# A change to a kernel

A Trainium2 kernel in raw Bass. Each change is traced through the code before it is run; then its result is given, and at the end why.

## The inputs

From the reference program:

~~~python
D_MODEL = 2048
BATCH = 1
SEQ = 256
DEPTH = 1
GRID_W = 64
CTX_LEN = 256
MIX_WIDTH = D_MODEL
DA_HEADS = 8
DA_QK_DIM = 64
DA_V_DIM = 2 * DA_QK_DIM
DA_WIDTH = DA_HEADS * DA_V_DIM
NA_HEADS = 8
NA_HEAD_DIM = 128
NA_WIDTH = NA_HEADS * NA_HEAD_DIM
NA_WIN_ROWS = 8
NA_WIN_COLS = 16
Q_BLOCK = 128
ROPE_BASE = 10000.0
NORM_EPS = 1e-6
SUBLN_EPS = 1e-5
IN_COLS = 4 * DA_WIDTH + 4 * NA_WIDTH
NA_OFF = 4 * DA_WIDTH
CHUNK = 64
D_MIX = D_MODEL
D_CONV = D_MIX // 2
D_MLSTM = D_MIX - D_CONV
CONV_K = 3
M_HEADS = 8
M_HEAD_DIM = D_MLSTM // M_HEADS
D_IN = 3 * D_CONV + 4 * D_MLSTM + 2 * M_HEADS
PEER_HEADS = 8
N_KEYS = 128
N_EXPERTS = N_KEYS * N_KEYS
PEER_TOPK = 16
PEER_QDIM = 256
PEER_HALF = PEER_QDIM // 2
PEER_BLOCK = 128
ALPHA = (2 * DEPTH) ** 0.25
BETA = (8 * DEPTH) ** -0.25
LN_EPS = 1e-5
_drawn_inputs = setup_inputs
def setup_inputs(seed=0):
    out = dict(first_inputs(seed))
    for name, value in second_inputs(seed + 1).items():
        if name != "x":
            out[name + "_2"] = value
    return out
def setup_inputs(seed=0):
    import zlib
    import numpy as np
    out = dict(_drawn_inputs(seed))
    spreads = {}
    factors = {'norm_g': 8.0,
     'b_mod': 3.572,
     'lam_q1': 8.0,
     'lam_k1': 8.0,
     'lam_q2': 3.851,
     'lam_k2': 8.0,
     'subln_g': 8.0,
     'rpb': 8.0,
     'ln_in_b_2': 4.67,
     'conv_b_2': 8.0,
     'mh_norm_g_2': 5.159,
     'ln1_b_2': 5.065,
     'ln2_b_2': 5.616}
    for name, (base, spread) in spreads.items():
        noise = np.random.default_rng([zlib.crc32(name.encode()), seed]).standard_normal(out[name].shape)
        drawn = base * np.exp(spread * noise) if base else spread * noise
        out[name] = __import__('jax').numpy.asarray(drawn.astype(out[name].dtype))
    for name, factor in factors.items():
        out[name] = (out[name] * factor).astype(out[name].dtype)
    return out
~~~

## The kernel

This version passes the check below. Parts that the changes do not touch are left out, as marked.

~~~python
import concourse.bass as bass
from concourse import mybir
from contextlib import ExitStack, contextmanager
T = 256
D = 2048
P = 128
KT = D // P
TT = T // P
WA = 1024
HEADS = 8
SLAB = 1024
LAMBDA_INIT = 0.2
# ... lines 13 to 18 left out
NRAW = 4
# ... lines 20 to 24 left out
def loop(eng, count, step=1):
    with eng.Fori(0, count // step) as i:
        yield i * step if step > 1 else i
def peer_block_kernel(nc, io):
    F, R = mybir.dt.float32, mybir.dt.float32r
# ... lines 30 to 52 left out
    with ctx:
# ... lines 54 to 56 left out
        w_hi = [keep(f"w_hi{i}", [P, SLAB], R) for i in range(2)]
        w_lo = [keep(f"w_lo{i}", [P, SLAB], R) for i in range(2)]
        raw_ready = [lasting_sem(f"raw_ready{i}") for i in range(NRAW)]
        hi_ready = lasting_sem("hi_ready")
        lo_ready = lasting_sem("lo_ready")
        multiplied = lasting_sem("multiplied")
        HALVES = [slice(0, SLAB // 2), slice(SLAB // 2, SLAB)]
        def halves(reg, m):
            return 2 * m if reg is None else reg * 2 + 2 * m
        def past(reg, n, scale=1):
            return n if reg is None else (reg if scale == 1 else reg * scale) + n
        def pairs(eng, before, body, items=2 * HEADS):
# ... lines 69 to 75 left out
        def wait_multiplied(eng, reg, n):
            eng.wait_ge(multiplied, halves(reg, n) + 4)
# ... lines 78 to 98 left out
        def round_slab(act, reg, m):
            raw_wait(act, (reg, m))
            for x, half in enumerate(HALVES):
                act.wait_ge(multiplied, halves(reg, m) + (x + 1))
                act.activation(w_hi[m % 2][:, half], raw[:, m % NRAW, half], ACT.Copy).then_inc(hi_ready, 1)
        def split_slab(dve, reg, m):
            for x, half in enumerate(HALVES):
                dve.wait_ge(hi_ready, halves(reg, m) + (x + 1))
                dve.tensor_tensor(w_lo[m % 2][:, half], raw[:, m % NRAW, half], w_hi[m % 2][:, half].bitcast(F),
                                  ALU.subtract).then_inc(lo_ready, 1)
# ... lines 109 to 114 left out
        def feature_slab(pe, out, reg, m, half, x_hi, x_lo, cols):
            for k in range(8):
                if k % 4 == 0:
                    pe.wait_ge(lo_ready, halves(reg, m) + (k // 4 + 1))
                c = slice(k * P, (k + 1) * P)
                kk = 8 * half + k
                last = mm3(pe, out, (w_hi[m % 2][:, c], w_lo[m % 2][:, c]),
                           (x_hi[:, kk, cols], x_lo[:, kk, cols]), kk == 0, kk == KT - 1)
                if k % 4 == 3:
                    last.then_inc(multiplied, 1)
        def token_slab(pe, outs, reg, m, g, x_hi, x_lo):
            for k in range(2):
                pe.wait_ge(lo_ready, halves(reg, m) + (k + 1))
                c = slice(k * 512, (k + 1) * 512)
                kk = 2 * g + k
# ... lines 130 to 133 left out
                last.then_inc(multiplied, 1)
        PS = ctx.enter_context(nc.psum_tensor("PS", [P, 8, 512], F))
# ... lines 136 to 145 left out
        def small_load(eng, dst, src):
            eng.dma_start(dst, src).then_inc(small, 16)
# ... lines 148 to 178 left out
        def transpose_z(pe, src, b, z_tr, from_act, from_dve):
            if b >= 4:
                pe.wait_ge(from_dve if b % 2 else from_act, b // 2 - 1)
# ... lines 182 to 185 left out
            last.then_inc(z_tr, 1)
        def first_products(pe, out, src, m, x_hi, x_lo, z_tr, from_act, from_dve, parted):
            for b in range(5):
                transpose_z(pe, src, b, z_tr, from_act, from_dve)
            for b in range(KT // 2):
                half, k0 = b // 4, 2 * b % 8
                pe.wait_ge(parted, b + 1)
                if k0 % 4 == 0:
                    pe.wait_ge(lo_ready, 2 * (m + half) + (k0 // 4 + 1))
                for k in (k0, k0 + 1):
                    c = slice(k * P, (k + 1) * P)
                    kk = 8 * half + k
                    last = mm3(pe, out, (w_hi[(m + half) % 2][:, c], w_lo[(m + half) % 2][:, c]),
                               (x_hi[:, kk, :], x_lo[:, kk, :]), kk == 0, kk == KT - 1)
                if k0 % 4 == 2:
                    last.then_inc(multiplied, 1)
                if b < 3:
                    transpose_z(pe, src, b + 5, z_tr, from_act, from_dve)
        def affine_act(act, b, y, g, z_tr, parted, from_act):
            act.wait_ge(z_tr, b + 1)
            if b >= 4:
                act.wait_ge(parted, b - 3)
            for k in range(2):
                kk = 2 * b + k
                i = act.activation(y[:, b % 4, k, :], PS[:, BANKS[b % 4], k * T:(k + 1) * T], ACT.Identity,
                                   bias=lnc[:, g + 1, kk:kk + 1], scale=lnc[:, g, kk:kk + 1])
            i.then_inc(from_act, 1)
        def affine_dve(dve, b, y, g, z_tr, parted, from_dve):
            dve.wait_ge(z_tr, b + 1)
            if b >= 4:
                dve.wait_ge(parted, b - 3)
            for k in range(2):
                kk = 2 * b + k
                i = dve.tensor_scalar(y[:, b % 4, k, :], PS[:, BANKS[b % 4], k * T:(k + 1) * T],
                                      lnc[:, g, kk:kk + 1], lnc[:, g + 1, kk:kk + 1], ALU.mult, ALU.add)
            i.then_inc(from_dve, 1)
        def head_act(act, y, g, x_hi, m, z_tr, from_act, from_dve, head_hi, parted):
            def hi(b):
                act.wait_ge(from_dve if b % 2 else from_act, b // 2 + 1)
                act.activation(x_hi[:, 2 * b:2 * b + 2, :], y[:, b % 4, :, :], ACT.Copy).then_inc(head_hi, 1)
# ... lines 226 to 236 left out
        def head_dve(dve, y, g, x_hi, x_lo, m, z_tr, from_dve, head_hi, parted):
            def lo(b):
                dve.wait_ge(head_hi, b + 1)
                dve.tensor_tensor(x_lo[:, 2 * b:2 * b + 2, :], y[:, b % 4, :, :], x_hi[:, 2 * b:2 * b + 2, :].bitcast(F),
                                  ALU.subtract).then_inc(parted, 1)
# ... lines 242 to 253 left out
        def last_pair(pe, outs, m, x_hi, x_lo, first_tile):
            for t in range(TT):
                tok = slice(t * P, (t + 1) * P)
                for g in (6, 7):
                    n = m + g - 6
                    for k in range(2):
                        if t == 0:
                            pe.wait_ge(lo_ready, 2 * n + k + 1)
                        kk = 2 * g + k
# ... lines 263 to 265 left out
                        if t:
                            last.then_inc(multiplied, 1)
# ... lines 268 to 276 left out
        def finish_piece(dve, hz, n, par, par_in, made):
            x, t, c = n // 8, n // 4 % 2, n % 4
            if n == 0:
                dve.wait_ge(par_in[0], par_in[1])
# ... lines 281 to 290 left out
        with ExitStack() as first:
            def buf(name, shape, dt=F, where=first):
                return where.enter_context(nc.sbuf_tensor(name, shape, dt))
# ... lines 294 to 309 left out
            def opening(q_sb, k_sb, v_sb, g_sb, at, ph):
# ... lines 311 to 360 left out
                with stage() as blk:
# ... lines 362 to 402 left out
                    def _(pe):
                        pe.sem_inc(multiplied, 4 + 2 * N_MOD)
                        pe.wait_ge(ident_in, 16)
                        for g in range(16):
# ... lines 407 to 411 left out
                            for k in range(4):
                                kk = 4 * q4 + k
# ... lines 414 to 482 left out
                    def _(act):
# ... lines 484 to 487 left out
                        def turn_out(g):
                            t, q4 = g // 4, g % 4
                            act.wait_ge(tr, g + 1)
                            act.activation(xT[:, 4 * q4:4 * q4 + 4, t * P:(t + 1) * P],
                                           PS[:, g % 6, :].rearrange("p (k c) -> p k c", k=4), ACT.Copy).then_inc(tr_out, 1)
# ... lines 493 to 504 left out
                        def key_round(k):
# ... lines 506 to 508 left out
                            for half in HALF_KEYS:
                                act.activation(w_hi[k % 2][:, half], wk_raw[:, k % 3, half], ACT.Copy).then_inc(key_hi, 1)
                        def row_copy(k):
# ... lines 512 to 514 left out
                            act.activation(srow[:, k % 2, :], PS[:, 6 + k % 2, 0:T], ACT.Copy).then_inc(row_out, 1)
                        def rounded(k):
                            act.wait_ge(affine, k + 1)
                            act.activation(x_hi[:, k, :], xT[:, k, :], ACT.Copy).then_inc(x_round, 1)
# ... lines 519 to 532 left out
                        def key_copy(n, at):
# ... lines 534 to 538 left out
                            act.activation(staged_k[:, n % KB, :], PS[:, at, 0:T], ACT.Copy).then_inc(k_staged, 1)
# ... lines 540 to 542 left out
                        for n in range(HEADS):
# ... lines 544 to 550 left out
                            act.activation(staged_q[:, n % 4, :], PS[:, 6 + n % 2, 0:T], ACT.Copy).then_inc(q_staged, 1)
# ... lines 552 to 567 left out
                    def _(dve):
# ... lines 569 to 602 left out
                        def modulate(k):
# ... lines 604 to 611 left out
                            for w in range(2):
                                part = xT[:, k, w * T:(w + 1) * T]
# ... lines 614 to 645 left out
                        def rope(x):
                            is_key, n = TURNS[x]
                            src = staged_k[:, n % KB, :] if is_key else staged_q[:, n % 4, :]
                            dst = (k_sb if is_key else q_sb)[:, n, 0:T]
# ... lines 650 to 655 left out
                            dve.tensor_tensor(dst, roped[:, x % 2, 0, :], roped[:, x % 2, 1, :], ALU.add).then_inc(turned, 1)
                        dve.sem_inc(lo_ready, 2 * N_MOD)
# ... lines 658 to 677 left out
            def weigh_a(dve, step, g, mean, root):
                part = (1.0 - LAMBDA_INIT) ** 2
# ... lines 680 to 698 left out
            def project(q_a, k_a, v_a, q_sb, k_sb, v_sb, g_sb, ph):
# ... lines 700 to 706 left out
                acc_free, copied, mean, root, gate_mm, gate_out = (
# ... lines 708 to 715 left out
                with stage() as blk:
# ... lines 717 to 737 left out
                    def _(act):
                        act.sem_inc(acc_free, 2)
# ... lines 740 to 748 left out
                        def turned(e):
# ... lines 750 to 752 left out
                            act.activation(atT[:, e % 2, :], PS[:, TURN_BANK, :], ACT.Copy).then_inc(attnT_sb, 1)
# ... lines 754 to 760 left out
                        for i in range(ITEMS):
                            dst, width = (q_sb, T) if i < HEADS else (k_sb, 2 * T)
# ... lines 763 to 771 left out
                            act.activation(dst[:, i % HEADS, :], PS[:, i % 2, 0:width], ACT.Copy).then_inc(acc_free, 1)
# ... lines 773 to 841 left out
                    def _(pe):
# ... lines 843 to 868 left out
                        for i in range(ITEMS):
                            cols = slice(0, T) if i < HEADS else slice(0, 2 * T)
                            pe.wait_ge(acc_free, i + 1)
# ... lines 872 to 878 left out
                        for part, nt in ((2, 4), (3, 2)):
                            for c in range(2):
                                m1 = m0 + 16 * part + 8 * c
                                if part == 2 and c == 1:
                                    pe.wait_ge(acc_free, 18)
# ... lines 884 to 897 left out
            def attend_b(q_sb, k_sb, v_sb, g_sb, bias, ph):
# ... lines 899 to 906 left out
                with stage() as blk:
                    @blk.gpsimd
                    def _(pool):
                        clear_last_stage(pool)
                        def stage_head(reg, n):
                            pool.tensor_copy(qs[:, n % 2, :], q_sb[:, past(reg, n), :]).then_inc(head_in, 1)
# ... lines 913 to 919 left out
                    def _(pe):
                        def score(reg, e):
                            w, t = e // 2 % 2, e % 2
                            first_head = reg is None and e < 2
                            if t == 0 and not first_head:
                                pe.wait_ge(head_in, past(reg, e // 2 + 1))
                            if e >= 2:
                                pe.wait_ge(biased, past(reg, e - 1, 2))
# ... lines 928 to 934 left out
                        def item(reg, e):
                            t = e % 2
                            pe.wait_ge(exps, past(reg, e + 1, 2))
# ... lines 938 to 942 left out
                            pe.wait_ge(attnT_sb, past(reg, e + 1, 2))
                            pe.wait_ge(o_out, past(reg, e + 1, 2))
# ... lines 945 to 952 left out
                    def _(dve):
                        def add_bias(reg, e):
                            t = e % 2
                            dve.wait_ge(scores, past(reg, e + 1, 2))
# ... lines 957 to 959 left out
                            dve.wait_ge(biased, past(reg, e + 1, 2))
                            dve.tensor_reduce(sm[:, t, 0:1], sc[:, t, :], X, ALU.max, negate=True).then_inc(mx, 1)
                        def item(reg, e):
                            t = e % 2
                            dve.wait_ge(exps, past(reg, e + 1, 2))
                            dve.wait_ge(o_out, past(reg, e + 1, 2))
# ... lines 966 to 973 left out
                    def _(act):
                        act.preload_act_table(ACT.Exp)
                        def exponential(reg, e):
                            t = e % 2
                            act.wait_ge(mx, past(reg, e + 1, 2))
                            act.activation(at_[:, t, :], sc[:, t, :], ACT.Exp, bias=sm[:, t, 0:1],
                                           accum_out=sm[:, t, 1:2]).then_inc(exps, 1)
                        def head_out(reg, e):
                            t = e % 2
                            act.wait_ge(pv, past(reg, e + 1, 2))
                            act.wait_ge(recips, past(reg, e + 1, 2))
# ... lines 985 to 988 left out
                        def item(reg, e):
                            t = e % 2
                            act.wait_ge(attnT, past(reg, e + 1, 2))
                            act.activation(atT[:, t, :], PS[:, 4 + t, :], ACT.Copy).then_inc(attnT_sb, 1)
# ... lines 993 to 1005 left out
            with ExitStack() as ph:
# ... lines 1007 to 1016 left out
                gate_b = nc.alloc_sbuf_tensor_at("gate_b", [P, D], F, offset=q_at + (4 * WA + TT * HEADS * T) * 4)
                bias_in, blank = sem("bias_in"), sem("blank")
                g_late = nc.alloc_sbuf_tensor_at("g_b", [P, TT, WA], F, offset=nc.sbuf_base)
# ... lines 1020 to 1025 left out
            with ExitStack() as ph:
                oc_hi = buf("oc_hi", [P, KT, T], R, ph)
                oc_lo = buf("oc_lo", [P, KT, T], R, ph)
# ... lines 1029 to 1037 left out
                with stage() as blk:
# ... lines 1039 to 1051 left out
                    def _(pe):
                        both = [o_a, o_b]
                        def turn(b):
# ... lines 1055 to 1057 left out
                            for k in range(2):
                                for t in range(TT):
                                    kk = 2 * b + k
                                    src = both[kk // 8][:, t, (kk % 8) * P:(kk % 8 + 1) * P]
# ... lines 1062 to 1077 left out
                    def _(act):
                        def turned(b):
                            act.wait_ge(tr, b + 1)
                            act.activation(oc_hi[:, 2 * b:2 * b + 2, :], PS[:, b % 4, :].rearrange("p (k t) -> p k t", k=2),
                                           ACT.Copy).then_inc(rnd, 1)
# ... lines 1083 to 1093 left out
                        for i in range(N_OUT - 1):
                            round_slab(act, None, m0 + i + 1)
# ... lines 1096 to 1101 left out
                        round_slab(act, None, m0 + N_OUT)
# ... lines 1103 to 1111 left out
                    def _(dve):
# ... lines 1113 to 1142 left out
                        for i in range(N_OUT - 1):
                            split_slab(dve, None, m0 + i + 1)
# ... lines 1145 to 1184 left out
                        scale_of(dve, step, 1).then_inc(scaled, 1)
                        dve.wait_ge(scaled, 2)
                        z_dve(dve, h_buf, 1, slice(0, D // 2))
        second = ExitStack()
        ctx.enter_context(second)
        def buf2(name, shape, dt=F, where=second):
            return where.enter_context(nc.sbuf_tensor(name, shape, dt))
# ... lines 1192 to 1202 stand in the diff
        o2 = buf2("o2", [P, TT, WA])
        hm_at = nc.sbuf_base
        hm = buf2("hm", [P, TT, HEADS, P])
        y_in = nc.alloc_sbuf_tensor_at("y_in", [P, 4, 2, T], F, offset=hm_at)
        par = [nc.alloc_sbuf_tensor_at(f"parb{i}", [P, D], F, offset=mix_at + i * D * 4) for i in range(2)]
        mh_g = buf2("mh_g", [P, WA])
        row = buf2("row", [HEADS, 8, T])
        neg = buf2("neg", [HEADS, HEADS, T])
        a_sb, c_sb = (buf2(x, [P, 2, T]) for x in ("a_sb", "c_sb"))
        yc = buf2("yc", [P, 2, 2, T])
        ee = buf2("ee", [P, 2, 3, P])
        ss = buf2("ss2", [P, 2, 3, P])
        z = buf2("z", [P, 2, T + 2])
        num = buf2("num", [P, 2, TT, P + 1])
        v2 = buf2("v2", [P, TT, HEADS, P + 1])
        gates = buf2("gates", [P, TT, 16])
        bg = buf2("bg", [P, 16])
        cv = buf2("cv", [P, 4, HEADS])
        lg = buf2("lg", [P, TT, 5, HEADS])
        colb = buf2("colb", [P, TT, 2, HEADS])
        den = buf2("den", [P, 2, 3, TT])
# ... lines 1224 to 1232 stand in the diff
        (a_copied, c_copied, zed, conved, mixed_hi, mixed, scores, tri, exps, wts, nums, num_sb, hms, asked_c, given_c, recip_c,
         scaled, tr_c, rnd_c, cp_c) = (
            sem(x + "_3") for x in ("a_copied", "c_copied", "zed", "conved", "mixed_hi", "mixed", "scores", "tri", "exps", "wts",
                                    "nums", "num_sb", "hms", "asked_c", "given_c", "recip_c", "scaled", "tr_c", "rnd_c", "cp_c"))
        ln_in, h_made, resid, asked, given, scaled_t, first_tile = (
            sem(x + "_4") for x in ("ln_in", "h_made", "resid", "asked", "given", "scaled_t", "first_tile"))
        m0 = base["in2"]
# ... lines 1240 to 1244 left out
        with stage() as blk:
# ... lines 1246 to 1252 left out
            def _(pool):
                clear_last_stage(pool)
                pool.dma_start(cv[:, :, :].rearrange("p a b -> p (a b)"), io["conv_cols"]).then_inc(par_in, 16)
                pool.dma_start(wg[:, :, :].rearrange("p a b -> p (a b)"), io["w_gate_cols"]).then_inc(par_in, 16)
                pool.dma_start(bg[:, :], bcast(io["b_gate"])).then_inc(par_in, 16)
                pool.dma_start(eye8[:, :], io["consts"][0:HEADS, C_EYE8:C_EYE8 + HEADS]).then_inc(par_in, 16)
                pool.dma_start(mh_g[:, :], bcast(io["mh_g"])).then_inc(par_in, 16)
# ... lines 1260 to 1262 left out
                pool.memset(v2[:, :, :, P:P + 1], 1.0).then_inc(zeroed, 1)
                pool.wait_ge(par_in, 80)
                pool.wait_ge(vo_free, 4)
                for e in range(HEADS):
                    if e:
                        pool.wait_ge(scores, e + 1)
                    o = o2[:, :, e * P:(e + 1) * P]
                    pool.tensor_tensor(o, o, mh_g[:, None, e * P:(e + 1) * P].broadcast_to([P, TT, P]), ALU.mult).then_inc(o_gate, 1)
                    pool.wait_ge(mixed_hi, e + 1)
                    pool.tensor_tensor(mix_lo[:, e, :], yc[:, e % 2, 1, :], mix_hi[:, e, :].bitcast(F), ALU.subtract)\
                        .then_inc(mixed, 1)
# ... lines 1274 to 1286 stand in the diff
                    tok = slice(t * P, (t + 1) * P)
                    for k in range(KT):
                        at = t * 32
                        def both():
                            return pe.matmul(PS[:, 6, at:at + 32], h_hi[:, k, tok], wg_parts[:, k, :], start=(k == 0),
                                             stop=(k == KT - 1))
                        if k == 0:
                            both()
                        pe.matmul(PS[:, 6, at:at + 16], h_lo[:, k, tok], wg_hi[:, k, :], start=False, stop=False)
                        if k:
                            last = both()
                last.then_inc(gates_done, 1)
                for c in range(4):
                    if c >= 2:
                        pe.wait_ge(vo_free, c - 1)
                    for g in range(8):
                        token_slab(pe, [PS[:, 2 * (c % 2) + t, :] for t in range(TT)], None, m0 + 32 + 8 * c + g, g, h_hi, h_lo)
                        if (c, g) == (0, 4):
                            pe.wait_ge(g_dve, 1)
                            pe.wait_ge(acc_free, 2 * HEADS + 2)
# ... lines 1307 to 1310 left out
                        if (c, g) == (1, 4):
                            pe.wait_ge(g_em, 1)
                            pe.wait_ge(par_in, 80)
# ... lines 1314 to 1320 left out
                def score(e):
                    w = e % 2
                    if e == 0:
                        pe.wait_ge(vo_free, 4)
                    if e >= 2:
                        pe.wait_ge(wts, e - 1)
                    q, k = q2[:, e, :], k2[:, e, :]
# ... lines 1328 to 1340 left out
                for e in range(HEADS):
                    for part, freed in enumerate((a_copied, c_copied, zed)):
                        if e:
                            pe.wait_ge(freed, e)
                        for half in range(2):
                            feature_slab(pe, PS[:, 5 + part, 0:T], None, mc + 6 * e + 2 * part + half, half, h_hi, h_lo, slice(0, T))
                            if (part, half) == (0, 1):
# ... lines 1348 to 1373 left out
                                pe.wait_ge(cp_c, b - 1)
                            for k in range(2):
                                for t in range(TT):
                                    last = pe.transpose(PS[:, 6 + b % 2, (2 * k + t) * P:(2 * k + t + 1) * P],
                                                        hm[:, t, 2 * b + k, :], ident)
                            last.then_inc(tr_c, 1)
            @blk.scalar
# ... lines 1381 to 1402 stand in the diff
                        i = 8 * c + g
                        round_slab(act, None, m0 + 32 + i + 1)
                        if i == 1:
                            act.wait_ge(g_abs, 1)
                            act.activation(lg[:, :, 2, :], lg[:, :, 1, :], ACT.Exp).then_inc(g_exp, 1)
                            act.wait_ge(g_exp, 1)
                            act.activation(lg[:, :, 3, :], lg[:, :, 2, :], ACT.Ln, bias=cst[:, C_ONES:C_ONES + 1]).then_inc(g_ln, 1)
                        if i == 6:
                            act.wait_ge(g_tr, 1)
                            act.activation(row[:, 0:2, :], PS[0:HEADS, 7, :].rearrange("p (a t) -> p a t", a=2), ACT.Copy)\
# ... lines 1413 to 1416 left out
                        if i == 14:
                            act.wait_ge(g_trb, 1)
                            act.activation(colb[:, :, :, :].rearrange("p t a h -> p (t a h)"), PS[:, 7, 0:32], ACT.Copy)\
                               .then_inc(g_col, 1)
                    wait_multiplied(act, None, m0 + 32 + 8 * c + 8)
                    if c < 2:
                        act.wait_ge(zeroed, 1)
                    for t in range(TT):
                        if c < 2:
                            i = act.activation(v2[:, t, 4 * c:4 * c + 4, 0:P],
                                               PS[:, 2 * (c % 2) + t, :].rearrange("p (h e) -> p h e", h=4), ACT.Copy)
                        else:
                            i = act.activation(o2[:, t, (c - 2) * 512:(c - 1) * 512], PS[:, 2 * (c % 2) + t, :], ACT.Sigmoid)
                    i.then_inc(vo_free, 1)
                act.preload_act_table(ACT.Exp)
                def a_copy(e):
# ... lines 1433 to 1435 left out
                    act.activation(a_sb[:, e % 2, :], PS[:, 5, 0:T], ACT.Copy).then_inc(a_copied, 1)
                def c_copy(e):
# ... lines 1438 to 1440 left out
                    act.activation(c_sb[:, e % 2, :], PS[:, 6, 0:T], ACT.Copy).then_inc(c_copied, 1)
# ... lines 1442 to 1448 left out
                def num_copy(e):
# ... lines 1450 to 1452 left out
                    act.activation(num[:, e % 2, :, :], PS[:, 4, 0:2 * (P + 1)].rearrange("p (t e) -> p t e", t=2),
                                   ACT.Copy).then_inc(num_sb, 1)
                def mix_round(e):
                    act.wait_ge(conved, e + 1)
                    act.activation(mix_hi[:, e, :], yc[:, e % 2, 1, :], ACT.Copy).then_inc(mixed_hi, 1)
                act.wait_ge(h_made, 16)
                for e in range(HEADS):
                    for s in range(6):
                        round_slab(act, None, mc + 6 * e + s + 1)
# ... lines 1462 to 1471 left out
                for i in range(N_OUT2):
                    round_slab(act, None, mo + i + 1)
# ... lines 1474 to 1480 left out
                    if i == 6:
                        act.wait_ge(recip_c, 1)
                        for h in range(HEADS):
                            n = HEADS + h
                            act.activation(hm[:, 1, h, :], hm[:, 1, h, :], ACT.Copy, scale=hv[:, n, 4:5]).then_inc(scaled, 1)
                    if 8 <= i < 12:
                        b = i - 8
                        act.wait_ge(tr_c, b + 1)
                        act.activation(mix_hi[:, 8 + 2 * b:10 + 2 * b, :], PS[:, 6 + b % 2, :].rearrange("p (k t) -> p k t", k=2),
                                       ACT.Copy).then_inc(rnd_c, 1)
# ... lines 1491 to 1498 left out
                z_act(act, zb, 1, slice(D // 2, D))
            @blk.vector
            def _(dve):
                step = chain(dve, "dve_in2")
                head_dve(dve, y_in, 0, h_hi, h_lo, m0, z_tr, from_dve, head_hi, parted)
                for s in range(1, NRAW):
                    split_slab(dve, None, m0 + s + 1)
# ... lines 1506 to 1519 stand in the diff
                        step(x)
                        for t in range(TT):
                            x = dve.tensor_tensor(gates[:, t, :], gates[:, t, :], PS[:, 6, t * 32 + 16:t * 32 + 32], ALU.add)
                        step(x)
                        step(dve.tensor_scalar(lg[:, :, 1, :], gf, -1.0, None, ALU.mult))
                        step(dve.tensor_tensor(lg[:, :, 1, :], lg[:, :, 1, :], gf, ALU.min))
                        dve.tensor_copy(lg[:, :, 0, :], gi).then_inc(g_abs, 1)
# ... lines 1527 to 1541 left out
                    if 16 <= i < 20:
                        if i == 16:
                            dve.wait_ge(par_in, 80)
# ... lines 1545 to 1552 left out
                def conv_first(e):
                    u = e % 2
                    y, t = yc[:, u, 0, :], taps(e)
# ... lines 1556 to 1560 left out
                def conv_second(e):
                    u = e % 2
                    y, t = yc[:, u, 0, :], taps(e)
                    step(dve.scalar_tensor_tensor(y, z[:, u, 1:T + 1], t[1], y, ALU.mult, ALU.add))
                    step(dve.scalar_tensor_tensor(y, z[:, u, 0:T], t[0], y, ALU.mult, ALU.add))
                def conv_third(e):
# ... lines 1567 to 1569 left out
                    dve.tensor_tensor(yc[:, e % 2, 1, :], yc[:, e % 2, 0, :], a_sb[:, e % 2, :], ALU.mult).then_inc(conved, 1)
# ... lines 1571 to 1605 left out
                for e in range(HEADS):
                    for s in range(6):
                        split_slab(dve, None, mc + 6 * e + s + 1)
# ... lines 1609 to 1634 left out
                for i in range(N_OUT2):
                    if i < N_OUT2 - 1:
                        split_slab(dve, None, mo + i + 1)
# ... lines 1638 to 1680 left out
        def buf3(name, shape, dt=F, where=top):
            return where.enter_context(nc.sbuf_tensor(name, shape, dt))
        GB = 2
        pick_at = nc.sbuf_base
        pick = buf3("pick", [P, 4, 2 * T])
        hT = top.enter_context(ExitStack())
        h_hi_at = nc.sbuf_base
        h_both = buf3("h2", [P, KT, 2, T], R, hT)
        h_hi, h_lo = h_both[:, :, 0, :], h_both[:, :, 1, :]
        wt_at = nc.sbuf_base
# ... lines 1691 to 1705 left out
        with ExitStack() as ph:
# ... lines 1707 to 1725 left out
            z_tr, from_act, from_dve, head_hi, parted, ln_out, h_made, keys_in, q_free, s_done, s_free, tk_q = (
                sem(x + "_5") for x in ("z_tr", "from_act", "from_dve", "head_hi", "parted", "ln_out", "h_made", "keys_in", "q_free",
                                        "s_done", "s_free", "tk_q"))
            q0 = base["wq"]
            tk, sh, g_exp, g_ready, scattered, acc_free = (
                sem(x + "_u") for x in ("tk", "sh", "g_exp", "g_ready", "scattered", "acc_free"))
# ... lines 1732 to 1736 left out
            low_out, gelued = (sem(x + "_u") for x in ("low_out", "gelued"))
            part = pick[:, GB:2 * GB, :].rearrange("p a (b t) -> p (a b) t", b=2)
# ... lines 1739 to 1743 left out
            def round_half(act, m, x, done):
                raw_wait(act, (None, m))
                act.wait_ge(multiplied, done)
                act.activation(w_hi[m % 2][:, HALVES[x]], raw[:, m % NRAW, HALVES[x]], ACT.Copy).then_inc(hi_ready, 1)
            def split_half(dve, m, x, rounded):
                dve.wait_ge(hi_ready, rounded)
                dve.tensor_tensor(w_lo[m % 2][:, HALVES[x]], raw[:, m % NRAW, HALVES[x]], w_hi[m % 2][:, HALVES[x]].bitcast(F),
                                  ALU.subtract).then_inc(lo_ready, 1)
# ... lines 1752 to 1754 left out
            with stage() as blk:
# ... lines 1756 to 1770 left out
                def _(pool):
# ... lines 1772 to 1781 left out
                    def weigh(reg, n):
# ... lines 1783 to 1785 left out
                        pool.wait_ge(g_in[b], past(reg, 16 * (n // (2 * GB) + 1), 8 // GB))
# ... lines 1787 to 1793 left out
                    pool.wait_ge(acc_free, JW + 2)
# ... lines 1795 to 1816 left out
                def _(pe):
                    def query(reg, n):
                        r2 = None if reg is None else reg * 2
# ... lines 1820 to 1838 left out
                    def experts(reg, j):
                        pe.wait_ge(acc_free, j + 1 if reg is None else reg + (j + 1))
                        r2 = None if reg is None else reg * 2
                        for half in range(2):
                            feature_slab(pe, PS[:, 6 + j % 2, 0:T], r2, m0 + 2 * j + half, half, h_hi, h_lo, slice(0, T))
                    def experts_wide(reg, j):
                        pe.wait_ge(acc_free, past(reg, j + 1))
                        r2 = None if reg is None else reg * 2
                        for half in range(2):
                            m = m0 + 2 * j + half
                            for k in range(8):
                                if k % 4 == 0:
                                    pe.wait_ge(lo_ready, halves(r2, m) + (k // 4 + 1))
                                c = slice(k * P, (k + 1) * P)
                                kk = 8 * half + k
# ... lines 1854 to 1857 left out
                                if k % 4 == 3:
                                    last.then_inc(multiplied, 1)
# ... lines 1860 to 1865 left out
                    def expert_slab(j, m, n, a, first, last_one):
                        if a == 0:
                            pe.wait_ge(wj_split, past(j, n + 1))
                        for c in range(2):
                            pe.wait_ge(lo_ready, halves(None if j is None else j * 2, m) + (c + 1))
# ... lines 1871 to 1875 left out
                            last.then_inc(multiplied, 1)
                    expert_slab(None, v0, 0, 0, True, False)
                    pe.wait_ge(acc_free, N_KEYS + 2)
# ... lines 1879 to 1885 left out
                    for q in range(4):
                        for n in range(N_KEYS - 2, N_KEYS):
# ... lines 1888 to 1890 left out
                            pe.wait_ge(lo_ready, 2 * m + q % 2 + 1 if q < 2 else 2 * (v0 + N_V - 2) + 2 * (q - 2) + i + 1)
# ... lines 1892 to 1896 left out
                            last.then_inc(multiplied, 1)
                def round_weights(act, j, u):
                    n = past(j, u)
                    act.wait_ge(weighed, past(j, u // 2 * 2 + 2))
                    if j is not None or u:
                        wait_multiplied(act, None if j is None else j * 2, v0 - 2 + 2 * u)
                    act.activation(wj_hi[u % 2][:, :], wt[:, n, :], ACT.Copy).then_inc(wj_round, 1)
                def rest_weights(dve, j, u):
                    n = past(j, u)
                    dve.wait_ge(wj_round, past(j, u + 1))
                    dve.tensor_tensor(wj_lo[u % 2][:, :], wt[:, n, :], wj_hi[u % 2][:, :].bitcast(F), ALU.subtract).then_inc(wj_split, 1)
                @blk.scalar
                def _(act):
# ... lines 1910 to 1913 left out
                    act.activation(qp[:, 0, :], PS[:, 6, 0:T], ACT.Copy).then_inc(q_free, 1)
                    def query(reg, n):
                        r2 = None if reg is None else reg * 2
                        for s in range(2):
                            round_slab(act, r2, q0 + 2 * n + s + 1)
                        wait_multiplied(act, r2, q0 + 2 * n + 2)
                        act.activation(qp[:, n % 2, :], PS[:, 2 + n % 2, 0:T], ACT.Copy).then_inc(q_free, 1)
# ... lines 1921 to 1935 left out
                    def experts(reg, j, b=None):
                        r2 = None if reg is None else reg * 2
                        round_two(r2, j, b)
                        wait_multiplied(act, r2, m0 + 2 * j + 2)
                        act.activation(wt[:, j if reg is None else reg + j, :], PS[:, 6 + j % 2, 0:T], ACT.Gelu).then_inc(acc_free, 1)
# ... lines 1941 to 1945 left out
                    act.sem_inc(acc_free, 2)
# ... lines 1947 to 1951 left out
                    def wide(reg, j, b=None):
                        r2 = None if reg is None else reg * 2
# ... lines 1954 to 1957 left out
                        wait_multiplied(act, r2, m0 + 2 * j + 2)
                        act.wait_ge(acc_free, past(reg, j + 1))
                        if b is not None:
                            act.wait_ge(g_ready, b + 1)
                        act.activation(part[:, j % 2, :], PS[:, 6 + j % 2, T:2 * T], ACT.Copy).then_inc(low_out, 1)
                    def gelu(reg, j):
                        act.wait_ge(acc_free, past(reg, j + 3))
                        act.activation(wt[:, past(reg, j), :], part[:, 2 + j % 2, :], ACT.Gelu).then_inc(gelued, 1)
# ... lines 1966 to 1998 left out
                def _(dve):
# ... lines 2000 to 2004 left out
                    def rank(reg, n):
                        r2 = None if reg is None else reg * 2
# ... lines 2007 to 2033 left out
                    def picks(reg, h):
# ... lines 2035 to 2037 left out
                        def written(k):
                            dve.wait_ge(tk, past(reg, h * per + k + 1, per))
# ... lines 2040 to 2113 left out
                    def add_low(reg, j):
                        dve.wait_ge(low_out, past(reg, j - JW + 1))
                        dve.wait_ge(gelued, past(reg, j - 1))
                        dve.tensor_tensor(part[:, 2 + j % 2, :], PS[:, 6 + j % 2, 0:T], part[:, j % 2, :], ALU.add).then_inc(acc_free, 1)
# ... lines 2118 to 2156 left out
                    def residual(q):
                        dve.wait_ge(multiplied, LAST + 2 * q + 2)
# ... lines 2159 to 2231 left out
    half = lambda o: np.concatenate([feature_slabs(w_in[:, o:o + 2 * WA]), token_slabs(w_in[:, o + 2 * WA:o + 4 * WA])])
# ... lines 2233 to 2276 left out
~~~

## The check

Each version is built for the chip and then run in the instruction-level simulator with its race detector on. The run must end, and the outputs must be finite and agree with the reference within bounds. A version can fail by a data race, a semaphore race, a deadlock, NaN or inf, wrong values, a read of memory that it has not written, or a refusal by the build. The simulator fills memory that was never written with NaN and refuses most reads of bytes that still belong to an earlier tile.

## Change 1, to the kernel above

~~~diff
--- before.py
+++ after.py
@@ -1192,11 +1192,15 @@
         mix_at = nc.sbuf_base
         mix_hi = buf2("mix_hi", [P, KT, T], R)
         mix_lo = buf2("mix_lo", [P, KT, T], R)
+        h_at = nc.sbuf_base
         h_hi = buf2("h_hi", [P, KT, T], R)
         h_lo = buf2("h_lo", [P, KT, T], R)
+        h_pair = nc.alloc_sbuf_tensor_at("h_pair", [P, 2, KT, T], R, offset=h_at)
         zb = nc.alloc_sbuf_tensor_at("zb", [P, TT, D], F, offset=nc.sbuf_base)
+        qk_at = nc.sbuf_base
         q2 = buf2("q2", [P, HEADS, T])
         k2 = buf2("k2", [P, HEADS, T])
+        qk2 = nc.alloc_sbuf_tensor_at("qk2", [P, 2 * HEADS, T], F, offset=qk_at)
         wg_parts = buf2("wg_parts", [P, KT, 32], R)
         wg_hi, wg_lo = wg_parts[:, :, 0:16], wg_parts[:, :, 16:32]
         wg = buf2("wg", [P, KT, 16])
@@ -1224,9 +1228,9 @@
         eye8 = buf2("eye8", [HEADS, HEADS])
         st = buf2("st", [P, TT, HEADS, 6])
         hv = buf2("hv", [P, TT * HEADS, 6])
-        (z_tr, from_act, from_dve, head_hi, parted, par_in, wg_round, wg_split, gates_done, zeroed, acc_free, vo_free) = (
+        (z_tr, from_act, from_dve, head_hi, parted, par_in, wg_round, wg_split, gates_done, zeroed, acc_free, vo_free, low_out) = (
             sem(x + "_2") for x in ("z_tr", "from_act", "from_dve", "head_hi", "parted", "par_in", "wg_round", "wg_split",
-                                    "gates_done", "zeroed", "acc_free", "vo_free"))
+                                    "gates_done", "zeroed", "acc_free", "vo_free", "low_out"))
         (g_abs, g_exp, g_ln, g_dve, g_tr, g_rows, g_b, g_em, g_trb, g_col, o_gate, neg_made) = (
             sem(x + "_3") for x in ("g_abs", "g_exp", "g_ln", "g_dve", "g_tr", "g_rows", "g_b", "g_em", "g_trb", "g_col",
                                     "o_gate", "neg_made"))
@@ -1274,13 +1278,23 @@
             @blk.tensor
             def _(pe):
                 first_products(pe, PS[:, 6, 0:T], h_buf, m0, h_hi, h_lo, z_tr, from_act, from_dve, parted)
+                def both_parts(reg, u, m, half):
+                    for k in range(8):
+                        if k % 4 == 0:
+                            pe.wait_ge(lo_ready, halves(reg, m) + (k // 4 + 1))
+                        c = slice(k * P, (k + 1) * P)
+                        kk = 8 * half + k
+                        pe.matmul(PS[:, 6 + u, :], w_hi[m % 2][:, c], h_pair[:, :, kk, :], start=(kk == 0), stop=False)
+                        last = pe.matmul(PS[:, 6 + u, 0:T], w_lo[m % 2][:, c], h_hi[:, kk, :], start=False, stop=(kk == KT - 1))
+                        if k % 4 == 3:
+                            last.then_inc(multiplied, 1)
                 for half in range(2):
-                    feature_slab(pe, PS[:, 7, 0:T], None, m0 + 2 + half, half, h_hi, h_lo, slice(0, T))
+                    both_parts(None, 1, m0 + 2 + half, half)
                 with loop(pe, 2 * HEADS - 2, 2) as j:
                     for u in range(2):
                         pe.wait_ge(acc_free, j + (u + 3))
                         for half in range(2):
-                            feature_slab(pe, PS[:, 6 + u, 0:T], j * 2, m0 + 4 + 2 * u + half, half, h_hi, h_lo, slice(0, T))
+                            both_parts(j * 2, u, m0 + 4 + 2 * u + half, half)
                 pe.wait_ge(acc_free, 2 * HEADS + 1)
                 pe.wait_ge(wg_split, 1)
                 for t in range(TT):
@@ -1381,22 +1395,22 @@
             def _(act):
                 head_act(act, y_in, 0, h_hi, m0, z_tr, from_act, from_dve, head_hi, parted)
                 act.sem_inc(acc_free, 2)
-                def query_key(reg, dst, n, part, u, rounds=(0, 1)):
+                def query_key(reg, n, u):
                     r2 = None if reg is None else reg * 2
-                    for s in rounds:
-                        round_slab(act, r2, m0 + 16 * part + 2 * n + s + 1)
-                    wait_multiplied(act, r2, m0 + 16 * part + 2 * n + 2)
-                    act.activation(dst[:, past(reg, n), :], PS[:, 6 + u, 0:T], ACT.Copy).then_inc(acc_free, 1)
-                query_key(None, q2, 0, 0, 0, (1,))
-                query_key(None, q2, 1, 0, 1)
+                    for s in range(2):
+                        round_slab(act, r2, m0 + 2 * n + s + 1)
+                    wait_multiplied(act, r2, m0 + 2 * n + 2)
+                    act.wait_ge(acc_free, past(reg, n + 1))
+                    act.activation(yc[:, 0, u, :], PS[:, 6 + u, T:2 * T], ACT.Copy).then_inc(low_out, 1)
+                round_slab(act, None, m0 + 2)
+                wait_multiplied(act, None, m0 + 2)
+                act.activation(q2[:, 0, :], PS[:, 6, 0:T], ACT.Copy).then_inc(acc_free, 1)
+                query_key(None, 1, 1)
                 act.wait_ge(par_in, 80)
                 act.activation(wg_hi[:, :, :], wg[:, :, :], ACT.Copy).then_inc(wg_round, 1)
-                with loop(act, HEADS - 2, 2) as j:
+                with loop(act, 2 * HEADS - 2, 2) as j:
                     for u in range(2):
-                        query_key(j, q2, 2 + u, 0, u)
-                with loop(act, HEADS, 2) as j:
-                    for u in range(2):
-                        query_key(j, k2, u, 1, u)
+                        query_key(j, 2 + u, u)
                 act.preload_act_table_set("natural_log_exp_and_others")
                 for c in range(4):
                     for g in range(8):
@@ -1506,14 +1520,20 @@
                 dve.wait_ge(wg_round, 1)
                 dve.tensor_tensor(wg_lo[:, :, :], wg[:, :, :], wg_hi[:, :, :].bitcast(F), ALU.subtract).then_inc(wg_split, 1)
                 dve.wait_ge(zeroed, 1)
-                with loop(dve, 32 - NRAW, NRAW) as i:
+                def sum_parts(reg, n):
+                    dve.wait_ge(low_out, past(reg, n))
+                    dve.tensor_tensor(qk2[:, past(reg, n), :], PS[:, 6 + n % 2, 0:T], yc[:, 0, n % 2, :], ALU.add).then_inc(acc_free, 1)
+                with loop(dve, 2 * HEADS - 2, 2) as j:
                     for s in range(NRAW):
-                        split_slab(dve, i, m0 + NRAW + s + 1)
+                        split_slab(dve, j * 2, m0 + NRAW + s + 1)
+                        if s % 2 == 0:
+                            sum_parts(j, s // 2 + 1)
                 gi, gf = gates[:, :, 0:HEADS], gates[:, :, HEADS:16]
                 one = row[:, 7, :]
                 for i in range(32):
                     split_slab(dve, None, m0 + 32 + i + 1)
                     if i == 0:
+                        sum_parts(None, 2 * HEADS - 1)
                         dve.wait_ge(gates_done, 1)
                         for t in range(TT):
                             x = dve.tensor_tensor(gates[:, t, :], PS[:, 6, t * 32:t * 32 + 16], bg[:, :], ALU.add)
~~~

### Trace

1. Hunks in order.
   - Hunk 1: `h_pair` [P, 2, KT, T] is laid at `h_at` over `h_hi`/`h_lo`, and `qk2` [P, 16, T] at `qk_at` over `q2`/`k2`.
   - Hunk 2: new semaphore `low_out`.
   - Hunk 3 (PE): `both_parts` replaces `feature_slab` for items 1..15, banks 6/7, full 512 columns.
   - Hunk 4 (ACT): `query_key` copies columns T:2T into `yc[:, 0, u, :]` and raises `low_out`. Item 0 is still copied whole to `q2[:, 0, :]`.
   - Hunk 5 (DVE): `sum_parts` adds bank columns 0:T and `yc` into `qk2`, and raises `acc_free`. The split loop now steps j by 2 up to 14, and item 15 is summed at i == 0.

2. Layout. `h_hi` is 16*256*4 = 16384 bytes per partition and `h_lo` follows it at once. `h_pair[:, 0, kk, :]` is at kk*1024 and `h_pair[:, 1, kk, :]` at 16384 + kk*1024, exactly `h_hi[:, kk]` and `h_lo[:, kk]`. `q2` is 8192 bytes, so `qk2[:, 8 + e]` is `k2[:, e]`. Both aliases allocate nothing of their own, and their sizes are multiples of 32, so no padding gap opens between neighbours. `zb` keeps its address, which equals `qk_at`.

3. Arithmetic. The old three products are hi·hi, hi·lo and lo·hi. Now `w_hi` times the pair puts W_hi·x_hi in 0:T and W_hi·x_lo in T:2T, and `w_lo` times `h_hi` adds into 0:T. Adding the two halves gives the same three terms. The moving operand has 2*256 = 512 columns and the output one bank, 2 KiB, which is the limit in the Trainium skill's PSUM page. Partition comes from dim 0 alone, and the later dims step inside the row.

4. Written bits. At kk == 0 the wide matmul has `start=True`, clearing the bank and writing all 512 columns. The narrow one with `start=False` then finds its bits set and adds. For kk 1..15 both add. Is the missing stop on T:2T harmful? The wide one always has `stop=False`, and only 0:T sees `stop=True`. The PSUM page says `last_mm` behaves as 0x0 and that a synchronised read in the middle of a group is allowed. Whether the builder or simulator has a stricter view is not printed. The gates code puts its wide product last so that it carries the stop, which leaves a small doubt, but no printed rule makes this a fault.

5. Bank 7 at item 1. Could z-transposes still be in it? `first_products` waits `parted` up to 8. `parted` follows `head_hi`, which follows the reads out of PSUM by `affine_act`/`affine_dve`, so all are evacuated before `both_parts(None, 1, ...)`. The same wait covers `h_lo` being complete.

6. `acc_free` values. ACT adds 2, then item 0 makes 3. `sum_parts` of item n makes n+3. PE for item n = j+u+2 waits j+u+3 = n+1, the value after item n-2 is freed: n=2 waits 3, n=3 waits 4 (sum 1), n=9 waits 10 (sum 7), n=15 waits 16 (sum 13). The gates wait 17 = sum 14, freeing bank 6. PE at (0, 4) waits 18 = sum 15, freeing bank 7.

7. Can two incrementers meet one wait in different ways? Value 3 must come from ACT item 0. DVE's first increment waits `low_out` 1, which is raised by a later ACT activation. ScalarE's queue is strict FIFO per the Trainium skill's TensorE page, so item 0's increment precedes it. Later increments are all DVE's. The suspicion closes on `dve.wait_ge(low_out, past(reg, n))`.

8. `yc` slots. Item n writes `yc[:, 0, n % 2]` after `act.wait_ge(acc_free, past(reg, n + 1))`. For n=3 that is 4, meaning sum 1 has read slot 1. For n=2 it is 3, and slot 0 had no previous use. For n=15 it is 16, meaning sum 13. The loop uses `query_key(j, 2 + u, u)`, so the wait is j+3+u, matching. Later, `conv_first` and the multiply reuse `yc`. They are DVE writes behind DVE's own sums, with ACT writes ordered by `low_out`. Between sum 15 and the convolution stand 38 slabs and several chained waits.

9. Bank collision. ACT reads T:2T of the bank and DVE reads 0:T of the same bank. DVE starts only after `low_out` n, raised when ACT's read of that bank is complete. ACT's next read is of the other bank, and its read of this bank again waits through `multiplied` for PE item n+2, which waits for sum n. PE works meanwhile in the other bank. At gates time PE writes bank 6 while sum 15 reads bank 7. No overlap is found.

10. Slab counts. ACT: item 0 rounds m0+2, item 1 rounds m0+3 and m0+4, and loop item n rounds m0+2n+1 and m0+2n+2. The last is n=15 with m0+31 and m0+32. Then `round_slab(act, None, m0 + 32 + i + 1)` starts at m0+33. DVE: slabs to m0+4 before the loop, then m0+5+2j+s, 5..8 at j=0, 17..20 at j=6 and 29..32 at j=12, then m0+33. With `j * 2` a multiple of 4, the static `m % 2` and `m % NRAW` stay right. `both_parts` gives two `multiplied` per slab, as `feature_slab` does.

11. Items summed. s=0 gives n=j+1 and s=2 gives n=j+2: 1, 2 at j=0, 7, 8 at j=6, 13, 14 at j=12, and 15 at i == 0. The static parity 6 + n % 2 holds since j is even.

12. Deadlock? Sum n sits after split m0+2n+3 and before split m0+2n+4. Split 2n+3 needs its round in ACT's item n+1, first half of the work. That needs slab 2n+1 multiplied and ACT past item n. PE item n needs sum n-2, already done before split 2n. ACT item n needs the same sum. Split 2n+4 needs slab 2n+2 multiplied, which is PE item n+1 needing sum n-1, already done. At the end, split m0+33 needs slab m0+31 (item 15, needing sum 13), then sum 15 needs `low_out` 15, then `gates_done`. PE gates need 17, reached by sum 14. No cycle.

13. Readers of q and k. `score` reads `q2`/`k2`, now written by DVE through `qk2`. The wait `pe.wait_ge(acc_free, 2 * HEADS + 2)` at (0, 4) needs all 18 increments, so every sum has completed before `score(0)`. The bytes are the same under another name, as `y_in` over `hm` already is. A name-based refusal is not shown.

14. Legality. `sum_parts` has one PSUM input and one SBUF input, so the one-PSUM-input rule holds and fp32 is written to SBUF. The ACT copy is fp32 PSUM to SBUF. The `low_out_2` name differs from `low_out_u`.

15. Weighing. The riskiest new access is the reuse of `yc` and the shared bank read between ACT and DVE. It is closed by `act.wait_ge(acc_free, past(reg, n + 1))` and `dve.wait_ge(low_out, ...)`. Remaining doubt lies in the stop flag on T:2T and the alias names. The forecast is a pass.

Verdict before the run: it passes the check (chance of passing: 82 in 100).

### Result

The version read memory that it had not written, or went out of bounds.

~~~text
RuntimeError: Attempt to read data for sbuf tensor h_pair_8072 (id: 77) accessed memory that's potentially conflicting with
  - h_hi (line 1191, 
~~~

## Trying a fix

The message says that a read through `h_pair` touches memory potentially conflicting with `h_hi`; it is cut after `h_hi (line 1191, `, so any further names are not shown. `head_act` and `head_dve` write the bytes through `h_hi` and `h_lo`, while `both_parts` reads them through `h_pair`, placed by offset over both. The addresses agree, but these are separate tensors, and the simulator refuses most reads of bytes that belong to another one. The line that set it off is the `alloc_sbuf_tensor_at` of `h_pair`. A repair has to supply one tensor with slices as its halves, as `h_both` already does for the last stage; changing only the reads would lose the wide operand. `qk2` holds the same slip: `sum_parts` writes through it and `score` reads `q2` and `k2`. It is mended alike.

~~~diff
--- before.py
+++ after.py
@@ -1193,13 +1193,9 @@
         mix_hi = buf2("mix_hi", [P, KT, T], R)
         mix_lo = buf2("mix_lo", [P, KT, T], R)
-        h_at = nc.sbuf_base
-        h_hi = buf2("h_hi", [P, KT, T], R)
-        h_lo = buf2("h_lo", [P, KT, T], R)
-        h_pair = nc.alloc_sbuf_tensor_at("h_pair", [P, 2, KT, T], R, offset=h_at)
+        h_pair = buf2("h_pair", [P, 2, KT, T], R)
+        h_hi, h_lo = h_pair[:, 0, :, :], h_pair[:, 1, :, :]
         zb = nc.alloc_sbuf_tensor_at("zb", [P, TT, D], F, offset=nc.sbuf_base)
-        qk_at = nc.sbuf_base
-        q2 = buf2("q2", [P, HEADS, T])
-        k2 = buf2("k2", [P, HEADS, T])
-        qk2 = nc.alloc_sbuf_tensor_at("qk2", [P, 2 * HEADS, T], F, offset=qk_at)
+        qk2 = buf2("qk2", [P, 2 * HEADS, T])
+        q2, k2 = qk2[:, 0:HEADS, :], qk2[:, HEADS:2 * HEADS, :]
         wg_parts = buf2("wg_parts", [P, KT, 32], R)
         wg_hi, wg_lo = wg_parts[:, :, 0:16], wg_parts[:, :, 16:32]
~~~

Every writer and reader of the halves now names the same tensor, for both `h_pair` and `qk2`. The totals stay at 32768 and 16384 bytes per partition, so `zb` and all later tensors keep their addresses. Slices of slices are already used with `h_both` and `wg_parts`. What remains is a left-out line that may need a whole tensor handle, and the missing stop on columns T:2T, which the first fault may have hidden. A pass is the likelier outcome. Chance of passing: 82 in 100.

The patched version passed the check.

The run confirms that one tensor with views as its halves satisfies the check; it was not run on a chip. The stop left off columns T:2T raised no refusal either. Addresses, instructions and waits are the same as before, so the patch only quiets the check and gives up no overlap and no part of the change. The `qk2` hunk was not tested alone, so a refusal there is not proven.

## Why change 1 failed

The deciding rule comes from the check: most reads of bytes that still belong to an earlier tile are refused, whatever the address arithmetic says. Before the change each half was written and read under its own name.

The SBUF page describes an operand as a start address with steps. The views start where the alias's halves did, and `parted` orders the writes before the read. On that basis only the checker objects; the failing version was not run on a chip.

The trace in hindsight. Step 2 was the first miss. It matched the addresses but never asked under which name the bytes were written. Step 13 came to that question for `q2`/`k2` and dismissed it with "The bytes are the same under another name, as `y_in` over `hm` already is" and "A name-based refusal is not shown."

The addresses do coincide, but the conclusion drawn from them is false, and so is the second statement, since the check's own text announces such a refusal. `y_in` is no precedent: `affine_act` and `affine_dve` write it as `y`, and `hi` and `lo` read it through that same `y`, so its reads follow writes under its own name.

The exposure that step 13 named and let go, writes under `qk2` and reads under `q2` and `k2`, lay behind the point where the run stopped. The patched version removes it untested. Step 15 then ranked the `yc` reuse and the shared bank read as the riskiest accesses and left the alias names as a remaining doubt, when they were the fault. The recounted `acc_free`, slab and `yc` numbers of steps 6, 8 and 10 hold.

To carry over. When a change lays a second tensor over live ones with `alloc_sbuf_tensor_at`, list for each name its writes and its reads. Most reads of bytes written under another allocation are refused by this simulator even when addresses and waits are right, while views of one allocation are accepted.
